# A change to a kernel

A Trainium2 kernel in raw Bass. Each change is traced through the code before it is run; then its result is given, and at the end why.

## The inputs

From the reference program:

~~~python
D_MODEL = 1024
BATCH = 1
SEQ = 512
DEPTH = 2
EPS = 1e-6
HEAD_DIM = 64
MIX_WIDTH = D_MODEL
N_GROUPS = 4
GROUP_WIDTH = MIX_WIDTH // N_GROUPS
POOL_WINDOWS = (2, 4, 8, 16)
POOL_GROUP = GROUP_WIDTH // len(POOL_WINDOWS)
SWA_Q_HEADS = GROUP_WIDTH // HEAD_DIM
SWA_KV_HEADS = 2
SWA_GQA = SWA_Q_HEADS // SWA_KV_HEADS
SWA_WINDOW = 128
SWA_BLOCK = SWA_WINDOW
CONV_WIDTH = 3
DIFF_HEADS = GROUP_WIDTH // HEAD_DIM
DIFF_QK_DIM = HEAD_DIM // 2
DIFF_V_DIM = HEAD_DIM
Q_BLOCK = 128
SPLITS = (GROUP_WIDTH,
          SWA_Q_HEADS * HEAD_DIM, SWA_KV_HEADS * HEAD_DIM, SWA_KV_HEADS * HEAD_DIM,
          GROUP_WIDTH, GROUP_WIDTH, GROUP_WIDTH,
          DIFF_HEADS * 2 * DIFF_QK_DIM, DIFF_HEADS * 2 * DIFF_QK_DIM, DIFF_HEADS * DIFF_V_DIM)
IN_PROJ_WIDTH = sum(SPLITS)
PEER_HEADS = 8
PEER_KEYS = 128
PEER_EXPERTS = PEER_KEYS * PEER_KEYS
PEER_QUERY_DIM = 256
PEER_HALF = PEER_QUERY_DIM // 2
PEER_TOPK = 16
PEER_TOKEN_BLOCK = 128
_drawn_inputs = setup_inputs
def setup_inputs(seed: int = 0) -> dict:
    key = jax.random.key(seed)
    ks = jax.random.split(key, 24)
    nrm = lambda k, shape, scale: jax.random.normal(k, shape, jnp.float32) * scale
    gain = lambda k, shape: 1.0 + 0.02 * jax.random.normal(k, shape, jnp.float32)
    L = DEPTH
    return {
        "x": nrm(ks[0], (BATCH, SEQ, D_MODEL), 1.0),
        "norm1_g": gain(ks[1], (L, D_MODEL)),
        "w_in": nrm(ks[2], (L, D_MODEL, IN_PROJ_WIDTH), D_MODEL ** -0.5),
        "w_pool": nrm(ks[3], (L, len(POOL_WINDOWS), POOL_GROUP, POOL_GROUP), POOL_GROUP ** -0.5),
        "swa_q_norm": gain(ks[4], (L, HEAD_DIM)),
        "swa_k_norm": gain(ks[5], (L, HEAD_DIM)),
        "swa_sinks": nrm(ks[6], (L, SWA_Q_HEADS), 1.0),
        "conv_w": nrm(ks[7], (L, CONV_WIDTH, GROUP_WIDTH), CONV_WIDTH ** -0.5),
        "diff_q_norm": gain(ks[8], (L, DIFF_QK_DIM)),
        "diff_k_norm": gain(ks[9], (L, DIFF_QK_DIM)),
        "lam_q1": nrm(ks[10], (L, DIFF_QK_DIM), 0.1),
        "lam_k1": nrm(ks[11], (L, DIFF_QK_DIM), 0.1),
        "lam_q2": nrm(ks[12], (L, DIFF_QK_DIM), 0.1),
        "lam_k2": nrm(ks[13], (L, DIFF_QK_DIM), 0.1),
        "out_norm_g": gain(ks[14], (L, MIX_WIDTH)),
        "w_out": nrm(ks[15], (L, MIX_WIDTH, D_MODEL), MIX_WIDTH ** -0.5),
        "norm2_g": gain(ks[16], (L, D_MODEL)),
        "w_query": nrm(ks[17], (L, D_MODEL, PEER_HEADS * PEER_QUERY_DIM), D_MODEL ** -0.5),
        "sub_keys": nrm(ks[18], (L, 2, PEER_KEYS, PEER_HALF), PEER_HALF ** -0.5),
        "peer_u": nrm(ks[19], (L, PEER_EXPERTS, D_MODEL), D_MODEL ** -0.5),
        "peer_v": nrm(ks[20], (L, PEER_EXPERTS, D_MODEL), PEER_HEADS ** -0.5),
    }
def setup_inputs(seed=0):
    import zlib
    import numpy as np
    out = dict(_drawn_inputs(seed))
    spreads = {}
    factors = {'swa_q_norm': 2.946,
     'swa_k_norm': 2.768,
     'swa_sinks': 8.0,
     'diff_q_norm': 2.854,
     'diff_k_norm': 2.723}
    for name, (base, spread) in spreads.items():
        noise = np.random.default_rng([zlib.crc32(name.encode()), seed]).standard_normal(out[name].shape)
        drawn = base * np.exp(spread * noise) if base else spread * noise
        out[name] = __import__('jax').numpy.asarray(drawn.astype(out[name].dtype))
    for name, factor in factors.items():
        out[name] = (out[name] * factor).astype(out[name].dtype)
    return out
~~~

## The kernel

This version passes the check below. Parts that the changes do not touch are left out, as marked.

~~~python
import math
from contextlib import ExitStack
from itertools import chain as chain_of
import numpy as np
import concourse.bass as bass
from concourse import mybir
DEPTH, SEQ, DM = 2, 512, 1024
P = 128
HALF = 256
TT = HALF // P
NBLK = 2 * DEPTH
KD = DM // P
EPS = 1e-6
PAD = 16
HEADS, TOPK, NKEYS = 8, 16, 128
CH = 4
CHUNKS = HEADS * TT * TOPK // CH
SLOTS = 9
NDIAG = 4
WS = 4
BIG = 3.0e38
MASK = -1.0e30
ZQB, ZKB, ZQD, ZKD = (0, 1), 2, (3, 4), (5, 6)
NORMED = 7
ZP, ZH, ZG, ZC = (7, 8), (9, 12), (10, 13), (11, 14)
NZ = 15
NV = 3
AHEAD = (4, 2)
MEANS_AT, CONV_AT = (2, 4), (6, 8)
POOL_AT = 9
WBLOCKS = NZ + NV + 8 + 16
ITEMS = 16
YORDER = (4, 5, 0, 1, 2, 3, 6, 7)
SP_G1, SP_G2, SP_OG, SP_QKG, SP_CONV, SP_SINK, SP_LAM = 0, 8, 16, 24, 31, 37, 41
SP_N = SP_LAM + 128
CC_ID, CC_O64, CC_O32, CC_DB, CC_DD, CC_IOTA, CC_INVW, CC_CORR, CC_SLI, CC_EPS, CC_ID64 = (
    0, 128, 256, 384, 640, 1152, 1168, 1170, 1202, 1206, 1207)
QUAD = 64
CC_N = CC_ID64 + QUAD
def slope(h):
    return 2.0 ** -(h + 1)
def lam_init(layer):
    return 0.8 - 0.6 * float(np.exp(-0.3 * layer))
def layout_jobs(half):
    jobs = [(("xT", t, h), "dve", None) for t in range(TT) for h in range(2)]
    for i in range(NORMED + NV):
        jobs.append((("z", i), "act", i) if i < NORMED else (("v", i - NORMED), "act", i))
        if 0 < i <= NORMED:
            jobs.append((("n", i - 1), "act", None))
    scores = lambda a: [(("s", a, k), "dve", None) for k in range(1 if a < 8 else 2)]
    ahead = AHEAD[half]
    for a in range(ahead):
        jobs += scores(a)
    for a in range(ITEMS + 1):
        if a < ITEMS:
            jobs.append((("t", a), "act", None))
            if a + ahead < ITEMS:
                jobs += scores(a + ahead)
        if a:
            jobs.append((("o", a - 1), "act", None))
# ... lines 61 to 69 left out
    for i in range(16):
        jobs.append((("q", i), "act", NZ + NV + 8 + i))
        if i % 2:
            jobs.append((("sk", 0, i // 2), "act", None))
    jobs += [(("sk", 1, h), "act", None) for h in range(HEADS)]
    return jobs
JOBS = [layout_jobs(half) for half in range(2)]
NJOBS = len(JOBS[0])
JOB_AT = [{name: n for n, (name, _, _) in enumerate(jobs)} for jobs in JOBS]
JOB_BY = {name: by for name, by, _ in JOBS[0]}
JOBS_OF = {by: sum(b == by for _, b, _ in JOBS[0]) for by in ("act", "dve")}
JOB_NTH = [{name: sum(b == by for _, b, _ in jobs[:n + 1]) for n, (name, by, _) in enumerate(jobs)} for jobs in JOBS]
W_JOB = {w: name for name, _, w in JOBS[0] if w is not None}
BANKS = 6
def work(half):
    return ([9, 6, 6] + [8] * (NORMED + NV) + [6] + [11] * 8 + [12 if half else 10] * (ITEMS - 7)
            + [10] * (8 - ITEMS + POOL_AT) + [8] * 8 + [9, 6, 6] + [8, 8, 2] * HEADS + [3] * 4)
SLICES = len(work(0))
TAIL = 3 * (HEADS - 1) + 4
def item(a, t0):
    swa = a < 8
    t, h = t0 + a % 8 // 4, a % 4
    return swa, t, h, (max(t - 1, 0) if swa else 0)
def build(nc, x_d, wall_d, small_d, consts_d, g2b_d, late_d, uv_d, out_d):
    f32, u32 = mybir.dt.float32, mybir.dt.uint32
    ALU, ACT, AX = mybir.AluOpType, mybir.ActivationFunctionType, mybir.AxisListType.X
    ctx = ExitStack()
    with ctx:
        def sb(name, *shape, dt=f32):
            return ctx.enter_context(nc.sbuf_tensor(name, [P, *shape], dt))
        def sem(name):
            return ctx.enter_context(nc.semaphore(name))
# ... lines 102 to 115 left out
        xn = yT[:, :, :].rearrange("p i t -> p (i t)").rearrange("p (t d) -> p t d", t=TT)
        scores = sb("scores", TT, 16, NKEYS)
        w = sb("w", WS, KD, P)
        small = sb("small", DEPTH, SP_N)
# ... lines 120 to 136 left out
        xc = sb("xc", DM)
        top_v = sb("top_v", 2, TOPK)
        top_i = sb("top_i", 2, TOPK, dt=u32)
        top_f = sb("top_f", 2, TOPK)
        scratch = sb("scratch", 768)
        hot = scratch[:, 0:512].rearrange("p (k a) -> p k a", a=TOPK)
        sc2 = scratch[:, 512:768].rearrange("p (c k) -> p c k", c=2)
        pool_sum = scratch[:, 0:2 * (PAD + HALF)].rearrange("p (i t) -> p i t", i=2)
        cand = sb("cand", TOPK, TOPK)
        cand2 = sb("cand2", TOPK, TOPK)
        best_v = sb("best_v", TOPK)
        best_p = sb("best_p", TOPK, dt=u32)
        pos_u = sb("pos_u", 2, TOPK, dt=u32)
        pos_f = sb("pos_f", 2, TOPK)
        ij = sb("ij", 2, TOPK)
        idx = sb("idx", 2, TOPK, dt=u32)
        neg_best = sb("neg_best", 1)
        gate_e = sb("gate_e", TOPK)
        gate_s = sb("gate_s", 2)
        gate = sb("gate", 2, TOPK)
        hdot = sb("hdot", 2, CH)
        gel = sb("gel", 2, CH)
        amp = sb("amp", 2, CH)
        diag = sb("diag", NDIAG, QUAD)
        bank = [ctx.enter_context(nc.psum_tensor(f"bank{i}", [P, 512], f32)) for i in range(BANKS)]
        ysum = ctx.enter_context(nc.psum_tensor("ysum", [P, DM], f32))
# ... lines 163 to 185 left out
        s_ge = sem("s_ge")
        s_h = sem("s_h")
        s_hlast = sem("s_hlast")
        s_gl = sem("s_gl")
        s_gate = sem("s_gate")
        s_a = sem("s_a")
        s_dg = sem("s_dg")
        s_yc = sem("s_yc")
# ... lines 194 to 196 left out
        def ready(eng, m, name):
            eng.wait_ge(s_ready, m * NJOBS + JOB_AT[m % 2][name] + 1)
        def done(eng, m, name):
            by = JOB_BY[name]
            eng.wait_ge(s_done[by], m * JOBS_OF[by] + JOB_NTH[m % 2][name])
        def bank_of(m, name):
            return bank[(m * NJOBS + JOB_AT[m % 2][name]) % BANKS]
        ident = cc[:, CC_ID:CC_ID + P]
        ones64 = cc[:, CC_O64:CC_O64 + P]
# ... lines 206 to 208 left out
        CONSTS = 16 * 2
        def zcol(layer, first):
            return small[:, layer, first:first + 1]
        def z_home(i, half):
            c = half * HALF
            if i == ZKB:
                return kB[:, c:c + HALF]
            if i in ZKD:
                return kD[:, i - ZKD[0], c:c + HALF]
            if i in ZP:
                return pT[:, i - ZP[0], PAD + c:PAD + c + HALF]
            order = ZQB + ZQD + ZH + ZG + ZC
            return zt[:, order.index(i), :]
        def head_start(mixer, ran=0):
            for _ in range(SLICES - TAIL - ran):
                next(mixer)
            return mixer
        def interleave(m, mixer, peer, first, slices_first=False):
            slices = work((m + 1) % 2) if m + 1 < NBLK else []
            rest = mixer(m + 1) if m + 1 < NBLK else iter(())
            if m == 0:
                slices = [3] * 3 + work(0)[SLICES - TAIL + 3:] + slices
                rest = chain_of(first, rest)
            ran, spent, total = 0, 0, sum(slices)
            for c in range(CHUNKS):
                if not slices_first:
                    next(peer)
                while ran < len(slices) and spent * (CHUNKS - 2) < (c + 1) * total:
                    next(rest)
                    spent += slices[ran]
                    ran += 1
                if slices_first:
                    next(peer)
            for _ in peer:
                pass
            for _ in rest:
                pass
        block = ctx.enter_context(nc.Block())
        @block.sync
        def _(sp):
# ... lines 249 to 253 left out
            def load_w(n):
                m, b = divmod(n, WBLOCKS)
                if n >= WS:
                    pm, pb = divmod(n - WS, WBLOCKS)
                    ready(sp, pm, W_JOB[pb])
                sp.dma_start(w[:, n % WS, :, :], wall_d[m // 2, b]).then_inc(s_w[n % WS], 16)
# ... lines 260 to 263 left out
            sp.dma_start(x[:, TT:, :], x_t[:, TT:, :]).then_inc(s_xrest, 16)
            for n in range(WS, NBLK * WBLOCKS):
                load_w(n)
                m, b = divmod(n, WBLOCKS)
                if m and m % 2 == 0 and b == WS:
                    ready(sp, m - 1, ("sk", 1, HEADS - 1))
                    sp.dma_start(late[:, :, :], late_d[m // 2]).then_inc(s_late, 16)
                if m and m % 2 == 0 and b == NZ + NV + 12:
                    sp.wait_ge(s_h, (m - 1) * CHUNKS + CHUNKS // 2 + 1)
                    sp.dma_start(g2b[:, :], g2b_d[m // 2]).then_inc(s_g2b, 16)
            first = SEQ // P * (DEPTH - 1)
# ... lines 275 to 292 left out
        def mixer_pe(pe, m):
            layer, half = divmod(m, 2)
            t0 = half * TT
            def start(name):
                n = m * NJOBS + JOB_AT[half][name]
                if n >= BANKS:
                    pm, pj = divmod(n - BANKS, NJOBS)
                    done(pe, pm, JOBS[pm % 2][pj][0])
                return bank_of(m, name)
            def weights(b):
                n = m * WBLOCKS + b
                pe.wait_ge(s_w[n % WS], 16 * (n // WS + 1))
                return w[:, n % WS, :, :]
            def transposes(kind, which):
                yield
                for t in range(TT):
                    pe.wait_ge(s_xn, 4 * m + which + t + 1)
                    for h in range(2):
                        ps = start((kind, t, h))
                        for k in range(4):
                            d = 4 * h + k
                            mm = nc.tensor.transpose(ps[:, k * P:(k + 1) * P], xn[:, t, d * P:(d + 1) * P], ident)
                        mm.then_inc(s_ready, 1)
                    yield
            def project(name, b):
                wt = weights(b)
                ps = start(name)
                for d in range(KD):
                    mm = nc.tensor.matmul(ps[:, 0:HALF], wt[:, d, :], xnT[:, d, :], start=d == 0, stop=d == KD - 1)
                mm.then_inc(s_ready, 1)
# ... lines 323 to 345 left out
            def sum_squares(n):
                ps = start(("y", n))
                pe.wait_ge(s_sq, 15 * m + NORMED + n + 1)
                nc.tensor.matmul(ps[:, 0:HALF], ones64, sq[:, (15 * m + NORMED + n) % 2, :], start=True, stop=True)\
                    .then_inc(s_ready, 1)
            def attn_scores(a):
                swa, t, h, k0 = item(a, t0)
                tq, keys = (t - t0) * P, slice(k0 * P, (t + 1) * P)
                for mp in range(1 if swa else 2):
                    ps = start(("s", a, mp))
                    if swa:
                        rows = slice(64 * (h // 2), 64 * (h // 2) + 64)
                        q, k = zt[rows, h % 2, tq:tq + P], kB[rows, keys]
                    else:
                        row = 64 * (h % 2) + 32 * mp
                        rows = slice(row, row + 32)
# ... lines 362 to 367 left out
            for a in range(ITEMS + 1):
# ... lines 369 to 377 left out
                if a:
                    swa, t, h, k0 = item(a - 1, t0)
                    ps = start(("o", a - 1))
                    done(pe, m, ("t", a - 1))
                    col = (h // 2) * 64 if swa else P + h * 64
                    rows = slice(64 * (h % 2), 64 * (h % 2) + 64)
                    n = t + 1 - k0
# ... lines 385 to 404 left out
            for i in range(8):
                wt = weights(NZ + NV + i)
                ps = start(("out", i))
                for t in range(TT):
                    for n, c in enumerate(YORDER):
                        if i == t == 0 and n == 6:
                            pe.wait_ge(s_nrm, 15 * m + 15)
                        mm = nc.tensor.matmul(ps[:, t * P:(t + 1) * P], yT[:, c, t * P:(t + 1) * P], wt[:, c, :],
# ... lines 413 to 417 left out
            def key_scores(t, h):
                ps = start(("sk", t, h))
                done(pe, m, ("q", 2 * h + 1))
                for k in range(2):
                    hc = 2 * h + k
                    mm = nc.tensor.matmul(ps[:, k * P:(k + 1) * P], qT[:, hc, t * P:(t + 1) * P],
                                          skt[:, k, :], start=True, stop=True)
                mm.then_inc(s_ready, 1)
            for i in range(16):
                project(("q", i), NZ + NV + 8 + i)
                yield
                if i % 2:
                    key_scores(0, i // 2)
                    yield
            for h in range(HEADS):
                key_scores(1, h)
                if h % 2:
                    yield
        def chunk_pe(pe, c):
            for j in range(CH):
                n = c * CH + j
                k = n % (HEADS * TOPK)
                if k == 0 and n:
                    pe.wait_ge(s_x, n // (HEADS * TOPK))
                pe.wait_ge(s_dg, n + 1)
                for hf in range(2):
                    for q in range(2):
                        toks, outs = (slice(QUAD * i, QUAD * (i + 1)) for i in (q, hf))
                        mm = nc.tensor.matmul(ysum[outs, q * 512:(q + 1) * 512], diag[toks, n % NDIAG, :],
                                              gather[toks, n % SLOTS, DM + hf * 512:DM + (hf + 1) * 512],
                                              start=k == 0, stop=k == HEADS * TOPK - 1)
                mm.then_inc(s_yc, 1)
        def peer_pe(pe, m):
            for c in range(CHUNKS):
                chunk_pe(pe, m * CHUNKS + c)
                yield
        @block.tensor
        def _(pe):
            first = head_start(mixer_pe(pe, 0))
            for m in range(NBLK):
                interleave(m, lambda n: mixer_pe(pe, n), peer_pe(pe, m), first, slices_first=True)
        def mixer_act(act, m):
# ... lines 460 to 462 left out
            def x_rms(which):
                for t in range(TT):
                    if m == 0 and which == 0:
                        act.wait_ge(s_xin[t], 16)
                    nc.scalar.activation(xn[:, t, :], x[:, t0 + t, :], ACT.Square, accum_out=ss[:, which + t:which + t + 1])\
                        .then_inc(s_actc, 1)
                    actc[0] += 1
                    act.wait_ge(s_actc, actc[0])
                    nc.scalar.activation(sdv[:, which + t:which + t + 1], ss[:, which + t:which + t + 1], ACT.Sqrt,
                                         bias=eps, scale=mean).then_inc(s_sd, 1)
                for _ in range(TT + 1):
                    yield
            def square(n, src):
                nn = 15 * m + n
                if nn >= 2:
                    pm, pn = divmod(nn - 2, 15)
                    ready(act, pm, ("n", pn) if pn < NORMED else ("y", pn - NORMED))
                nc.scalar.activation(sq[:, nn % 2, :], src, ACT.Square).then_inc(s_sq, 1)
            def root(name, n, width):
                nn = 15 * m + n
                ready(act, m, name)
                if nn >= 2:
                    act.wait_ge(s_nrm, nn - 1)
                nc.scalar.activation(sd[:, nn % 2, :], bank_of(m, name)[:, 0:HALF], ACT.Sqrt, bias=eps,
                                     scale=1.0 / width).then_inc(s_done["act"], 1)
            def empty(name, out, in_):
                ready(act, m, name)
                nc.scalar.activation(out, in_, ACT.Copy).then_inc(s_done["act"], 1)
            if m == 0:
                act.wait_ge(s_const, CONSTS)
            elif m == 1:
                act.wait_ge(s_xrest, 16)
            elif layer:
                act.wait_ge(s_x, 2 * m - 2)
            if m:
                ready(act, m - 1, ("x2T", TT - 1, 1))
            yield from x_rms(0)
            for i in range(NORMED + NV):
                if i < NORMED:
                    empty(("z", i), z_home(i, half), bank_of(m, ("z", i))[:, 0:HALF])
                    done(act, m, ("z", i))
                    square(i, z_home(i, half))
                else:
                    empty(("v", i - NORMED), vAll[:, t0:t0 + TT, (i - NORMED) * P:(i - NORMED + 1) * P],
                          bank_of(m, ("v", i - NORMED))[:, 0:HALF].rearrange("p (t c) -> p t c", t=TT))
                if 0 < i <= NORMED:
                    root(("n", i - 1), i - 1, 64 if i - 1 <= ZKB else 32)
                yield
            ahead = AHEAD[half]
# ... lines 512 to 515 left out
            def square_y(n):
                if n in complete:
                    complete[n]()
                square(NORMED + n, yT[:, YORDER[n], :])
            def attn_exp(a):
                swa, t, h, k0 = item(a, t0)
                s, cols = a % ahead, (t + 1 - k0) * P
                act.wait_ge(s_nb, ITEMS * m + a + 1)
                scale = (64 ** -0.5) * slope(h) if swa else (32 ** -0.5) * slope(4 + h)
                for mp in range(1 if swa else 2):
                    e = nc.scalar.activation(at[:, s, mp, 0:cols], at[:, s, mp, 0:cols], ACT.Exp,
                                             bias=st[:, s, 2 + mp:3 + mp], scale=scale,
                                             accum_out=st[:, s, 4 + mp:5 + mp])
                if swa:
# ... lines 530 to 537 left out
            for a in range(ITEMS + 1):
                if a < ITEMS:
                    swa, t, h, k0 = item(a, t0)
                    cols = (t + 1 - k0) * P
                    if half == 0 and a + ahead - 1 < ITEMS:
                        attn_exp(a + ahead - 1)
                    ready(act, m, ("t", a))
                    nc.scalar.activation(ptb[:, a % ahead, 0:cols], bank_of(m, ("t", a))[:, 0:cols], ACT.Copy)\
                        .then_inc(s_done["act"], 1)
                if a:
                    swa, t, h, k0 = item(a - 1, t0)
                    rows = slice(64 * (h % 2), 64 * (h % 2) + 64)
                    empty(("o", a - 1), yT[rows, (2 if swa else 6) + h // 2, (t - t0) * P:(t - t0 + 1) * P],
                          bank_of(m, ("o", a - 1))[rows, 0:P])
                if a < NZ - NORMED:
# ... lines 553 to 559 left out
                if a >= POOL_AT:
                    square_y(a - POOL_AT)
                if half and a + ahead < ITEMS:
                    attn_exp(a + ahead)
                yield
            for n in range(ITEMS - POOL_AT, 8):
                if n + 1 < 8:
                    square_y(n + 1)
                root(("y", n), NORMED + n, 64)
                yield
            for i in range(8):
                yield
            done(act, m, ("out", 7))
            yield from x_rms(2)
            def key_scores(t, h):
                if m:
                    act.wait_ge(s_idx, TT * HEADS * (m - 1) + HEADS * t + h + 1)
                empty(("sk", t, h), scores[:, t, 2 * h:2 * h + 2, :],
                      bank_of(m, ("sk", t, h))[:, 0:2 * NKEYS].rearrange("p (c k) -> p c k", c=2))
            for i in range(16):
                empty(("q", i), qT[:, i, :], bank_of(m, ("q", i))[:, 0:HALF])
                yield
                if i % 2:
                    key_scores(0, i // 2)
                    yield
            for h in range(HEADS):
                key_scores(1, h)
                if h % 2:
                    yield
        def gate_exp(act, g):
            act.wait_ge(s_gm, g + 1)
            nc.scalar.activation(gate_e[:, :], best_v[:, :], ACT.Exp, bias=neg_best[:, :],
                                 accum_out=gate_s[:, 0:1]).then_inc(s_ge, 1)
        def last_diagonals(act, c):
            for j in range(CH):
                n, k = c * CH + j, c % 4 * CH + j
                act.wait_ge(s_hlast, j + 1)
                nc.scalar.activation(gel[:, c % 2, j:j + 1], hdot[:, c % 2, j:j + 1], ACT.Gelu).then_inc(s_gl, 1)
                act.wait_ge(s_gl, c + j + 1)
                nc.scalar.activation(amp[:, c % 2, j:j + 1], gel[:, c % 2, j:j + 1], ACT.Copy,
                                     scale=gate[:, c // 4 % 2, k:k + 1]).then_inc(s_a, 1)
                act.wait_ge(s_a, n + 1)
                act.wait_ge(s_yc, n - NDIAG + 1)
                nc.scalar.activation(diag[:, n % NDIAG, :], ident64, ACT.Copy, scale=amp[:, c % 2, j:j + 1]).then_inc(s_dg, 1)
        def diagonals(act, c):
            act.wait_ge(s_h, c + 1)
            nc.scalar.activation(gel[:, c % 2, :], hdot[:, c % 2, :], ACT.Gelu).then_inc(s_gl, 1)
            act.wait_ge(s_gl, c + 1)
            if c % 4 == 0:
                act.wait_ge(s_gate, c // 4 + 1)
            for j in range(CH):
                k = c % 4 * CH + j
                nc.scalar.activation(amp[:, c % 2, j:j + 1], gel[:, c % 2, j:j + 1], ACT.Copy,
                                     scale=gate[:, c // 4 % 2, k:k + 1]).then_inc(s_a, 1)
            for j in range(CH):
                n = c * CH + j
                act.wait_ge(s_a, n + 1)
                if n >= NDIAG:
                    act.wait_ge(s_yc, n - NDIAG + 1)
                nc.scalar.activation(diag[:, n % NDIAG, :], ident64, ACT.Copy, scale=amp[:, c % 2, j:j + 1]).then_inc(s_dg, 1)
        def peer_act(act, m):
            for c in range(CHUNKS):
                if m * CHUNKS + c == NBLK * CHUNKS - 1:
                    last_diagonals(act, m * CHUNKS + c)
                else:
                    diagonals(act, m * CHUNKS + c)
                g = m * TT * HEADS + c // 4 + 1
                if c % 4 == 1 and g < NBLK * TT * HEADS:
                    gate_exp(act, g)
                yield
        actc = [0]
        s_actc = sem("s_actc")
        @block.scalar
        def _(act):
            mixer = mixer_act(act, 0)
            next(mixer)
            act.wait_ge(s_lsum, 1)
            nc.scalar.activation(lam_e[:, :, :], lam_s[:, :, :], ACT.Exp).then_inc(s_lexp, 1)
            first = head_start(mixer, 1)
            gate_exp(act, 0)
            for m in range(NBLK):
                interleave(m, lambda n: mixer_act(act, n), peer_act(act, m), first)
        V = nc.vector
        chained = [0]
        def chain(dve, ins):
            chained[0] += 1
            ins.then_inc(s_chain, 1)
            dve.wait_ge(s_chain, chained[0])
        def mixer_dve(dve, m):
            layer, half = divmod(m, 2)
            t0 = half * TT
            def normalise_x(which, kind, gain, rr):
                for t in range(TT):
                    dve.wait_ge(s_sd, 4 * m + which + t + 1)
                    chain(dve, V.reciprocal(rr[t], sdv[:, which + t:which + t + 1]))
                    V.tensor_scalar(xn[:, t, :], x[:, t0 + t, :], rr[t], None, ALU.mult).then_inc(s_xn, 1)
                yield
                for t in range(TT):
                    for h in range(2):
                        ready(dve, m, (kind, t, h))
                        V.tensor_tensor(
# ... lines 661 to 665 left out
            def normalise(n, tile, gain):
                nn = 15 * m + n
                done(dve, m, ("n", n) if n < NORMED else ("y", n - NORMED))
                chain(dve, V.reciprocal(sd[:, nn % 2, :], sd[:, nn % 2, :]))
                V.scalar_tensor_tensor(tile, tile, gain, sd[:, nn % 2, :], ALU.mult, ALU.mult).then_inc(s_nrm, 1)
            if m == 0:
                for t in range(TT):
                    dve.wait_ge(s_xin[t], 16)
            elif m == 1:
                dve.wait_ge(s_xrest, 16)
            elif layer:
                dve.wait_ge(s_x, 2 * m - 2)
            yield from normalise_x(0, "xT", SP_G1, [r1[:, t:t + 1] for t in range(TT)])
# ... lines 679 to 684 left out
            def attn_bias(a):
                swa, t, h, k0 = item(a, t0)
                s, cols = a % ahead, (t + 1 - k0) * P
                scale = (64 ** -0.5) * slope(h) if swa else (32 ** -0.5) * slope(4 + h)
                for mp in range(1 if swa else 2):
                    ready(dve, m, ("s", a, mp))
                    bias = cc[:, CC_DB + 256 - cols:CC_DB + 256] if swa else cc[:, CC_DD + 512 - cols:CC_DD + 512]
                    V.tensor_tensor_reduce(out=at[:, s, mp, 0:cols], in0=bank_of(m, ("s", a, mp))[:, 0:cols], in1=bias,
                                           scale=1.0, scalar=-BIG, op0=ALU.add, op1=ALU.max,
                                           accum_out=st[:, s, mp:mp + 1]).then_inc(s_done["dve"], 1)
                done(dve, m, ("s", a, 0 if swa else 1))
                if swa:
                    chain(dve, V.tensor_scalar(st[:, s, 0:1], st[:, s, 0:1], scale, None, ALU.mult))
                    chain(dve, V.tensor_tensor(st[:, s, 0:1], st[:, s, 0:1],
                                               small[:, layer, SP_SINK + h:SP_SINK + h + 1], ALU.max))
                    V.tensor_scalar(st[:, s, 2:3], st[:, s, 0:1], -1.0, None, ALU.mult).then_inc(s_nb, 1)
                else:
                    V.tensor_scalar(st[:, s, 2:4], st[:, s, 0:2], -scale, None, ALU.mult).then_inc(s_nb, 1)
            def attn_weights(a):
                swa, t, h, k0 = item(a, t0)
                s, cols = a % ahead, (t + 1 - k0) * P
                dve.wait_ge(s_ex, ITEMS * m + a + 1)
                if swa:
                    chain(dve, V.tensor_tensor(st[:, s, 7:8], st[:, s, 4:5], st[:, s, 6:7], ALU.add))
                    chain(dve, V.reciprocal(st[:, s, 8:9], st[:, s, 7:8]))
                    V.tensor_scalar(at[:, s, 0, 0:cols], at[:, s, 0, 0:cols], st[:, s, 8:9], None, ALU.mult)\
                        .then_inc(s_pw, 1)
                else:
                    chain(dve, V.reciprocal(st[:, s, 8:10], st[:, s, 4:6]))
                    chain(dve, V.tensor_tensor(st[:, s, 10:11], st[:, s, 9:10], neg_lam[:, layer:layer + 1], ALU.mult))
# ... lines 715 to 718 left out
            def pool_tile(j):
                done(dve, m, ("z", ZP[j]))
                src = pT[:, j, c0:c0 + PAD + HALF]
                for lv in range(2 + 2 * j):
# ... lines 723 to 732 left out
                    if half == 0:
                        chain(dve, V.tensor_tensor(pd[rows, j, 0:PAD], dst[rows, PAD:2 * PAD],
                                                   cc[rows, CC_CORR + PAD * j:CC_CORR + PAD * (j + 1)], ALU.mult))
                        chain(dve, V.scalar_tensor_tensor(
                            pd[rows, j, 0:PAD], pd[rows, j, 0:PAD], cc[rows, CC_INVW + j:CC_INVW + j + 1],
                            pT[rows, j, PAD + c0:PAD + c0 + PAD], ALU.mult, ALU.subtract))
                    first = PAD if half == 0 else 0
                    e = V.scalar_tensor_tensor(pd[rows, j, first:HALF], dst[rows, PAD + first:PAD + HALF],
                                               cc[rows, CC_INVW + j:CC_INVW + j + 1],
                                               pT[rows, j, PAD + c0 + first:PAD + c0 + HALF], ALU.mult, ALU.subtract)
                    if part:
                        e.then_inc(s_pd, 1)
                        dve.wait_ge(s_pd, 2 * m + j + 1)
                    else:
                        chain(dve, e)
            def conv_tile(j):
                done(dve, m, ("z", ZC[j]))
                hh, gg, cg = (z_home(z[j], half) for z in (ZH, ZG, ZC))
                yc = yT[:, 4 + j, :]
                chain(dve, V.tensor_tensor(cT[:, j, PAD + c0:PAD + c0 + HALF], cg, hh, ALU.mult))
                tap = [cT[:, j, PAD + c0 - 2 + k:PAD + c0 - 2 + k + HALF] for k in range(3)]
                wc = [zcol(layer, SP_CONV + 2 * k + j) for k in range(3)]
                chain(dve, V.tensor_scalar(yc, tap[0], wc[0], None, ALU.mult))
                chain(dve, V.scalar_tensor_tensor(yc, tap[1], wc[1], yc, ALU.mult, ALU.add))
                chain(dve, V.scalar_tensor_tensor(yc, tap[2], wc[2], yc, ALU.mult, ALU.add))
                V.tensor_tensor(yc, yc, gg, ALU.mult).then_inc(s_cv, 1)
            def normalise_y(n):
                normalise(NORMED + n, yT[:, YORDER[n], :], zcol(layer, SP_OG + YORDER[n]))
# ... lines 761 to 764 left out
            for a in range(ITEMS + 1):
                if half == 0 and a + 1 < ITEMS:
                    attn_weights(a + 1)
                if a + ahead < ITEMS:
                    ready(dve, m, ("t", a))
                    attn_bias(a + ahead)
                if a in MEANS_AT:
                    pool_tile(MEANS_AT.index(a))
                if a in CONV_AT:
                    conv_tile(CONV_AT.index(a))
                if half and a + 1 < ITEMS:
                    attn_weights(a + 1)
                if a > POOL_AT:
                    normalise_y(a - POOL_AT - 1)
                yield
            for n in range(ITEMS - POOL_AT, 8):
                normalise_y(n)
                yield
            for i in range(8):
                ready(dve, m, ("out", i))
                V.tensor_tensor(x[:, t0:t0 + TT, i * P:(i + 1) * P],
                                bank_of(m, ("out", i))[:, 0:HALF].rearrange("p (t c) -> p t c", t=TT),
                                x[:, t0:t0 + TT, i * P:(i + 1) * P], ALU.add).then_inc(s_done["dve"], 1)
                yield
            done(dve, m, ("out", 7))
            yield from normalise_x(2, "x2T", SP_G2, [r2[:, t0 + t:t0 + t + 1] for t in range(TT)])
            for i in range(3 * HEADS + 4):
                yield
        def top16(dve, vals, spare, tv, ti):
            chain(dve, V.max(tv[:, 0:8], vals))
            V.max_index(ti[:, 0:8], tv[:, 0:8], vals)
            chain(dve, V.match_replace(spare, tv[:, 0:8], vals, -BIG))
            chain(dve, V.max(tv[:, 8:16], spare))
            chain(dve, V.max_index(ti[:, 8:16], tv[:, 8:16], spare))
        def route_keys(dve, m, head):
            t, h = divmod(head, HEADS)
            done(dve, m, ("sk", t, h))
            for c in range(2):
                top16(dve, scores[:, t, 2 * h + c, :], sc2[:, c, :], top_v[:, c, :], top_i[:, c, :])
            V.tensor_copy(top_f[:, :, :], top_i[:, :, :])
            chain(dve, V.tensor_tensor(cand[:, :, :], top_v[:, 0, :].unsqueeze(2).to_broadcast([P, TOPK, TOPK]),
                                       top_v[:, 1, :].unsqueeze(1).to_broadcast([P, TOPK, TOPK]), ALU.add))
        def route_experts(dve, m, head):
            g = m * TT * HEADS + head
            flat = lambda c: c[:, :, :].rearrange("p a b -> p (a b)")
            if g:
                dve.wait_ge(s_ge, g)
            top16(dve, flat(cand), flat(cand2), best_v, best_p)
            V.tensor_scalar(neg_best[:, :], best_v[:, 0:1], -1.0, None, ALU.mult).then_inc(s_gm, 1)
            V.tensor_scalar(pos_u[:, 0, :], best_p[:, :], 4, None, ALU.logical_shift_right)
            chain(dve, V.tensor_scalar(pos_u[:, 1, :], best_p[:, :], 15, None, ALU.bitwise_and))
            chain(dve, V.tensor_copy(pos_f[:, :, :], pos_u[:, :, :]))
            both = [P, 2 * TOPK, TOPK]
            chain(dve, V.tensor_tensor(
                hot[:, :, :], pos_f[:, :, :].rearrange("p c k -> p (c k)").unsqueeze(2).to_broadcast(both),
                cc[:, CC_IOTA:CC_IOTA + TOPK].unsqueeze(1).to_broadcast(both), ALU.is_equal))
            hot4 = hot[:, :, :].rearrange("p (c k) a -> p c k a", c=2)
            chain(dve, V.tensor_tensor(hot4, hot4, top_f[:, :, :].unsqueeze(2).to_broadcast([P, 2, TOPK, TOPK]), ALU.mult))
            chain(dve, V.tensor_reduce(ij[:, :, :].rearrange("p c k -> p (c k)"), hot[:, :, :], AX, ALU.add))
            V.scalar_tensor_tensor(idx[:, g % 2, :], ij[:, 0, :], float(NKEYS), ij[:, 1, :], ALU.mult, ALU.add)\
                .then_inc(s_idx, 1)
        def route_gate(dve, m, head):
            g = m * TT * HEADS + head
            dve.wait_ge(s_ge, g + 1)
            if g >= 2:
                dve.wait_ge(s_a, (g - 1) * TOPK)
            chain(dve, V.reciprocal(gate_s[:, 1:2], gate_s[:, 0:1]))
            V.tensor_scalar(gate[:, g % 2, :], gate_e[:, :], gate_s[:, 1:2], None, ALU.mult).then_inc(s_gate, 1)
        def peer_dve(dve, m):
            layer = m // 2
            def add_tile(tg):
                dve.wait_ge(s_yc, (tg + 1) * HEADS * TOPK)
                t = tg % (SEQ // P)
                for q in range(2):
                    for hf in range(2):
                        toks, outs = (slice(QUAD * i, QUAD * (i + 1)) for i in (q, hf))
                        part = x[toks, t, hf * 512:(hf + 1) * 512]
                        e = V.tensor_tensor(part, ysum[outs, q * 512:(q + 1) * 512], part, ALU.add)
                        if q == hf == 1:
                            e.then_inc(s_x, 1)
            per_tile = CHUNKS // TT
            for c in range(CHUNKS):
                cg = m * CHUNKS + c
                t = (m % 2) * TT + c // per_tile
                head = c // 4
                if c % per_tile == 0:
                    if c == 0:
                        done(dve, m, ("out", 7))
                        dve.wait_ge(s_g2b, 16 * (layer + 1))
                    chain(dve, V.scalar_tensor_tensor(xc[:, :], x[:, t, :], r2[:, t:t + 1], g2b[:, :],
                                                      ALU.mult, ALU.mult))
                if cg >= 2:
                    dve.wait_ge(s_gl, cg - 1)
                for j in range(CH):
                    n = cg * CH + j
                    dve.wait_ge(s_g[n % SLOTS], 16 * (n // SLOTS + 1))
                    e = V.tensor_tensor_reduce(out=gather[:, n % SLOTS, 0:DM], in0=gather[:, n % SLOTS, 0:DM],
                                               in1=xc[:, :], scale=1.0, scalar=0.0, op0=ALU.mult, op1=ALU.add,
                                               accum_out=hdot[:, cg % 2, j:j + 1])
                    if cg == NBLK * CHUNKS - 1:
                        e.then_inc(s_hlast, 1)
                    elif j == CH - 1:
                        e.then_inc(s_h, 1)
                if c % per_tile == 0 and cg:
                    add_tile(cg // per_tile - 1)
                nm, nh = divmod(m * TT * HEADS + head + 1, TT * HEADS)
                if nm < NBLK:
                    if c % 4 == 0:
                        route_keys(dve, nm, nh)
                    elif c % 4 == 1:
                        route_experts(dve, nm, nh)
                    elif c % 4 == 3:
                        route_gate(dve, nm, nh)
                yield
            if m == NBLK - 1:
                add_tile(m * TT + 1)
        @block.vector
        def _(dve):
            V.memset(pT[:, :, 0:PAD], 0.0).then_inc(s_prep, 1)
            V.memset(cT[:, :, 0:PAD], 0.0).then_inc(s_prep, 1)
            dve.wait_ge(s_const, CONSTS)
            for layer in range(DEPTH):
                lam = small[:, layer, SP_LAM:SP_LAM + 128].rearrange("p (a b k) -> p a b k", a=2, b=2)
                chain(dve, V.tensor_tensor(lam_t[:, layer, :, :], lam[:, :, 0, :], lam[:, :, 1, :], ALU.mult))
            V.tensor_reduce(lam_s[:, :, :], lam_t[:, :, :, :], AX, ALU.add).then_inc(s_lsum, 1)
            mixer = mixer_dve(dve, 0)
            for _ in range(3):
                next(mixer)
            for layer in range(DEPTH):
                for n, i in enumerate(ZQB + ZQD):
                    gcol = zcol(layer, SP_QKG + i)
                    chain(dve, V.tensor_tensor(gcol, gcol, cc[:, CC_SLI + n:CC_SLI + n + 1], ALU.mult))
                og = small[:, layer, SP_OG + 6:SP_OG + 8]
                chain(dve, V.tensor_scalar(og, og, 1.0 - lam_init(layer), None, ALU.mult))
            dve.wait_ge(s_lexp, 1)
            for layer in range(DEPTH):
                chain(dve, V.tensor_tensor(neg_lam[:, layer:layer + 1], lam_e[:, layer, 1:2], lam_e[:, layer, 0:1],
                                           ALU.subtract))
                chain(dve, V.tensor_scalar(neg_lam[:, layer:layer + 1], neg_lam[:, layer:layer + 1],
                                           -lam_init(layer), None, ALU.add))
            first = head_start(mixer, 3)
            route_keys(dve, 0, 0)
            route_experts(dve, 0, 0)
            route_gate(dve, 0, 0)
            for m in range(NBLK):
                interleave(m, lambda n: mixer_dve(dve, n), peer_dve(dve, m), first)
def columns():
    a, qb, kb, vb, h, b, c, qd, kd, vd = np.cumsum([0, 256, 256, 128, 128, 256, 256, 256, 256, 256])
    r = np.arange
    heads = lambda first, hs: np.concatenate([first + 64 * h + r(64) for h in hs])
    tiles = [heads(qb, (0, 2)), heads(qb, (1, 3)), kb + r(128), qd + r(128), qd + 128 + r(128),
             kd + r(128), kd + 128 + r(128), vb + r(128), vd + r(128), vd + 128 + r(128),
             a + r(128), a + 128 + r(128)]
    for j in range(2):
        tiles += [first + 128 * j + r(128) for first in (h, b, c)]
    return np.concatenate(tiles)
def layout_weights(w_in, w_out, w_query):
    both = np.concatenate([w_in[:, :, columns()], w_out, w_query], axis=2)
    tiled = both.reshape(DEPTH, KD, P, WBLOCKS, P)
    return np.ascontiguousarray(tiled.transpose(0, 3, 2, 1, 4))
def layout_small(i):
    out = np.zeros((P, DEPTH, SP_N), np.float32)
    for l in range(DEPTH):
        s = out[:, l]
        s[:, SP_G1:SP_G1 + 8] = i["norm1_g"][l].reshape(8, P).T
        s[:, SP_G2:SP_G2 + 8] = i["norm2_g"][l].reshape(8, P).T
        s[:, SP_OG:SP_OG + 8] = i["out_norm_g"][l].reshape(8, P).T
        for n, name in enumerate(["swa_q_norm"] * 2 + ["swa_k_norm"] + ["diff_q_norm"] * 2 + ["diff_k_norm"] * 2):
            g = i[name][l]
            s[:, SP_QKG + n] = np.tile(g, P // g.size)
        for k in range(3):
            for j in range(2):
                s[:, SP_CONV + 2 * k + j] = i["conv_w"][l, k, j * P:(j + 1) * P]
        s[:, SP_SINK:SP_SINK + 4] = i["swa_sinks"][l][None]
        s[:, SP_LAM:SP_LAM + 128] = np.concatenate([i[n][l] for n in ("lam_q1", "lam_k1", "lam_q2", "lam_k2")])[None]
    return out
def layout_consts():
    c = np.zeros((P, CC_N), np.float32)
# ... lines 943 to 949 left out
    c[:, CC_DD:CC_DD + 512] = np.where(dist >= 0, -dist * math.sqrt(32), MASK)
    c[:, CC_IOTA:CC_IOTA + TOPK] = np.arange(TOPK)[None]
    for j in range(2):
        for part in range(2):
# ... lines 954 to 962 left out
    c[:, CC_ID64:CC_ID64 + QUAD] = q % QUAD == np.arange(QUAD)[None]
    return c
def kernel(**inputs):
    import concourse.bacc as bacc
# ... lines 967 to 984 left out
    aps = [nc.dram_tensor(n, a.shape, mybir.dt.from_np(a.dtype), kind="ExternalInput").ap() for n, a in arrays.items()]
    out = nc.dram_tensor("y_out", (SEQ, DM), mybir.dt.float32, kind="ExternalOutput").ap()
    build(nc, *aps[:6], aps[6:], out)
    r = run(nc, [arrays], core_ids=[0])
    return r.results[0]["y_out"].reshape(1, SEQ, DM)
~~~

## The check

Each version is built for the chip and then run in the instruction-level simulator with its race detector on. The run must end, and the outputs must be finite and agree with the reference within bounds. A version can fail by a data race, a semaphore race, a deadlock, NaN or inf, wrong values, a read of memory that it has not written, or a refusal by the build. The simulator fills memory that was never written with NaN and refuses most reads of bytes that still belong to an earlier tile.

## Change 1, to the kernel above

~~~diff
--- before.py
+++ after.py
@@ -13,7 +13,8 @@
 EPS = 1e-6
 PAD = 16
 HEADS, TOPK, NKEYS = 8, 16, 128
-CH = 4
+CH = 2
+PH = TOPK // CH
 CHUNKS = HEADS * TT * TOPK // CH
 SLOTS = 9
 NDIAG = 4
@@ -592,12 +593,12 @@
                                  accum_out=gate_s[:, 0:1]).then_inc(s_ge, 1)
         def last_diagonals(act, c):
             for j in range(CH):
-                n, k = c * CH + j, c % 4 * CH + j
+                n, k = c * CH + j, c % PH * CH + j
                 act.wait_ge(s_hlast, j + 1)
                 nc.scalar.activation(gel[:, c % 2, j:j + 1], hdot[:, c % 2, j:j + 1], ACT.Gelu).then_inc(s_gl, 1)
                 act.wait_ge(s_gl, c + j + 1)
                 nc.scalar.activation(amp[:, c % 2, j:j + 1], gel[:, c % 2, j:j + 1], ACT.Copy,
-                                     scale=gate[:, c // 4 % 2, k:k + 1]).then_inc(s_a, 1)
+                                     scale=gate[:, c // PH % 2, k:k + 1]).then_inc(s_a, 1)
                 act.wait_ge(s_a, n + 1)
                 act.wait_ge(s_yc, n - NDIAG + 1)
                 nc.scalar.activation(diag[:, n % NDIAG, :], ident64, ACT.Copy, scale=amp[:, c % 2, j:j + 1]).then_inc(s_dg, 1)
@@ -605,12 +606,12 @@
             act.wait_ge(s_h, c + 1)
             nc.scalar.activation(gel[:, c % 2, :], hdot[:, c % 2, :], ACT.Gelu).then_inc(s_gl, 1)
             act.wait_ge(s_gl, c + 1)
-            if c % 4 == 0:
-                act.wait_ge(s_gate, c // 4 + 1)
+            if c % PH == 0:
+                act.wait_ge(s_gate, c // PH + 1)
             for j in range(CH):
-                k = c % 4 * CH + j
+                k = c % PH * CH + j
                 nc.scalar.activation(amp[:, c % 2, j:j + 1], gel[:, c % 2, j:j + 1], ACT.Copy,
-                                     scale=gate[:, c // 4 % 2, k:k + 1]).then_inc(s_a, 1)
+                                     scale=gate[:, c // PH % 2, k:k + 1]).then_inc(s_a, 1)
             for j in range(CH):
                 n = c * CH + j
                 act.wait_ge(s_a, n + 1)
@@ -623,8 +624,8 @@
                     last_diagonals(act, m * CHUNKS + c)
                 else:
                     diagonals(act, m * CHUNKS + c)
-                g = m * TT * HEADS + c // 4 + 1
-                if c % 4 == 1 and g < NBLK * TT * HEADS:
+                g = m * TT * HEADS + c // PH + 1
+                if c % PH == 2 and g < NBLK * TT * HEADS:
                     gate_exp(act, g)
                 yield
         actc = [0]
@@ -796,11 +797,12 @@
             chain(dve, V.match_replace(spare, tv[:, 0:8], vals, -BIG))
             chain(dve, V.max(tv[:, 8:16], spare))
             chain(dve, V.max_index(ti[:, 8:16], tv[:, 8:16], spare))
-        def route_keys(dve, m, head):
+        def route_keys(dve, m, head, c):
             t, h = divmod(head, HEADS)
             done(dve, m, ("sk", t, h))
-            for c in range(2):
-                top16(dve, scores[:, t, 2 * h + c, :], sc2[:, c, :], top_v[:, c, :], top_i[:, c, :])
+            top16(dve, scores[:, t, 2 * h + c, :], sc2[:, c, :], top_v[:, c, :], top_i[:, c, :])
+            if c == 0:
+                return
             V.tensor_copy(top_f[:, :, :], top_i[:, :, :])
             chain(dve, V.tensor_tensor(cand[:, :, :], top_v[:, 0, :].unsqueeze(2).to_broadcast([P, TOPK, TOPK]),
                                        top_v[:, 1, :].unsqueeze(1).to_broadcast([P, TOPK, TOPK]), ALU.add))
@@ -811,6 +813,8 @@
                 dve.wait_ge(s_ge, g)
             top16(dve, flat(cand), flat(cand2), best_v, best_p)
             V.tensor_scalar(neg_best[:, :], best_v[:, 0:1], -1.0, None, ALU.mult).then_inc(s_gm, 1)
+        def route_index(dve, m, head):
+            g = m * TT * HEADS + head
             V.tensor_scalar(pos_u[:, 0, :], best_p[:, :], 4, None, ALU.logical_shift_right)
             chain(dve, V.tensor_scalar(pos_u[:, 1, :], best_p[:, :], 15, None, ALU.bitwise_and))
             chain(dve, V.tensor_copy(pos_f[:, :, :], pos_u[:, :, :]))
@@ -846,7 +850,7 @@
             for c in range(CHUNKS):
                 cg = m * CHUNKS + c
                 t = (m % 2) * TT + c // per_tile
-                head = c // 4
+                head = c // PH
                 if c % per_tile == 0:
                     if c == 0:
                         done(dve, m, ("out", 7))
@@ -869,11 +873,13 @@
                     add_tile(cg // per_tile - 1)
                 nm, nh = divmod(m * TT * HEADS + head + 1, TT * HEADS)
                 if nm < NBLK:
-                    if c % 4 == 0:
-                        route_keys(dve, nm, nh)
-                    elif c % 4 == 1:
+                    if c % PH < 2:
+                        route_keys(dve, nm, nh, c % PH)
+                    elif c % PH == 2:
                         route_experts(dve, nm, nh)
-                    elif c % 4 == 3:
+                    elif c % PH == 3:
+                        route_index(dve, nm, nh)
+                    elif c % PH == 6:
                         route_gate(dve, nm, nh)
                 yield
             if m == NBLK - 1:
@@ -903,8 +909,10 @@
                 chain(dve, V.tensor_scalar(neg_lam[:, layer:layer + 1], neg_lam[:, layer:layer + 1],
                                            -lam_init(layer), None, ALU.add))
             first = head_start(mixer, 3)
-            route_keys(dve, 0, 0)
+            route_keys(dve, 0, 0, 0)
+            route_keys(dve, 0, 0, 1)
             route_experts(dve, 0, 0)
+            route_index(dve, 0, 0)
             route_gate(dve, 0, 0)
             for m in range(NBLK):
                 interleave(m, lambda n: mixer_dve(dve, n), peer_dve(dve, m), first)
~~~

### Trace

1. Hunks in order.
 a) `CH = 2`, new `PH = TOPK // CH` = 8. `CHUNKS` goes from 8·2·16/4 = 64 to 128. `hdot`, `gel` and `amp` become [2, 2]; `CHUNKS` feeds `interleave`, the `g2b` load and `per_tile`.
 b) `last_diagonals`: `k` and the `gate` slot come from `PH`.
 c) `diagonals`: the same, and the `s_gate` wait falls every 8 chunks.
 d) `peer_act`: `gate_exp` moves to `c % PH == 2`.
 e) `route_keys` handles one `c` per call: `top_v`, `top_i`, `sc2`; `top_f` and `cand` on the second call.
 f) `route_experts` is split and `route_index` is new: `best_p`, `pos_u`, `hot`, `ij`, `idx`, `s_idx`.
 g) `peer_dve`: `head = c // PH`, with phases 0, 1, 2, 3 and 6.
 h) The DVE prologue calls the split functions in order.

2. Hunks b and c. For c = 0, `k` is 0, 1; for c = 7, 14, 15; for c = 8, `gate` slot 1 with `k` = 0, 1. The last chunk is 511: n = 1022, 1023, `k` = 14, 15, slot 63 % 2 = 1. Its `s_gate` wait was passed at chunk 504. The `s_gl` wait `c + j + 1` is 512, then 513, after 511 earlier increments. These indices agree.

3. Does halving `CH` expose `amp[:, c % 2]`, since the `s_yc` waits of chunk c-1 reach only piece 2c-5, while chunk c-2 holds diagonals 2c-4 and 2c-3? The reader and the writer are both ACTIVATEs. The Trainium skill's PSUM page calls the ScalarE queue strict FIFO, and before the new `amp` write ACT waits `s_gl >= c + 1` on a Gelu issued after those diagonals. The reuse is covered by that wait.

4. `hdot` slot reuse: DVE waits `s_gl >= cg - 1`, the Gelu of chunk cg-2. `gate` slot reuse: `s_a >= (g - 1) * TOPK` counts pieces rather than chunks. For g = 2, at chunk 14, it asks for 16, the pieces of chunks 0 to 7. Both hold.

5. Hunks e and f: what lives across slices? `top_v[:, 0]` and `top_i[:, 0]` are written in phase 0 and read in phase 1; `cand` lives from 1 to 2, `best_p` from 2 to 3, `top_f` from 1 to 3. Each is a tensor of its own. `hot` and `sc2` share `scratch` with `pool_sum` (columns 0 to 543), but both are filled and consumed inside one call with chained waits. The middle lines of `pool_tile` are left out; its printed end waits on `s_pd` or chains. No value is kept in `scratch` across a yield by the new code.

6. `best_v` and `neg_best`: `route_experts` of g waits `s_ge >= g`, and ACT's `gate_exp(g)` waits `s_gm >= g + 1` after its chunk of phase 2. `route_gate` in phase 6 waits `s_ge >= g + 1`. ACT reaches `gate_exp` once `s_h` for the phase-2 chunk has come, and DVE raises that before `route_experts`. No cycle here.

7. Now the pacing in `interleave`, which depends on `CHUNKS`. `work` has 3+10+1+8+9+1+8+3+24+4 = 71 slices. `TAIL` is 25, so the head start runs 46. Where is ACT after 46? Printed yields ahead of `q` number 3+10+17+1+8+3 = 42, then 24+4 after, 70 in all. Block m = 2 calls `next(rest)` 71 times, which would raise StopIteration on a generator of only 70 yields. At least one yield therefore sits in the left-out lines before the attention loop (a yield in the loop would count 17 times), giving 43 before `q` 0. Steps 44, 45, 46 are `q` 0, `q` 1, `("sk", 0, 0)`. The next three slices are `q` 2, `q` 3 and `("sk", 0, 1)`.

8. The total for m = 0: `[3] * 3` is 9, `work(0)[49:]` is 6·18 + 12 = 120, and `work(1)` is 21+80+6+88+108+10+64+21+144+12 = 554. Sum: 683.

9. Passing code at c = 0: the condition is `spent * 62 < 683`. Values 0, 3, 6, 9 pass (9·62 = 558) and 17 stops, so four slices run, `("sk", 0, 1)` among them. Changed code: `spent * 126 < 683`. 0 passes; 3 gives 378 and passes; 6 gives 756 and stops. Two slices run, `q` 2 and `q` 3 only.

10. Does anything need `("sk", 0, 1)` in chunk 0? DVE at m = 0, c = 0 computes two `hdot` columns and brings `s_h` to 1. Then `nm, nh = divmod(0 + 0 + 1, 16)` = (0, 1), `c % PH < 2`, and `route_keys(dve, 0, 1, 0)` begins with `done(dve, m, ("sk", t, h))` for (0, 1). Only ACT's `empty(("sk", 0, 1), ...)` brings `s_done["act"]` to that count.

11. ACT in the same stretch: chunk 0 waits `s_h >= 1`, met. The first `s_gate` wait is met by the prologue. It emits diagonals 0 and 1, then slices `q` 2 and `q` 3. At c = 1, with `slices_first` False, `next(peer)` comes before any slice: `act.wait_ge(s_h, 2)`. The slice holding `("sk", 0, 1)` stands behind that wait on ACT's queue.

12. Can `s_h` reach 2? Its next increment is DVE's chunk 1, `e.then_inc(s_h, 1)`, which follows the `done` wait of step 10 on DVE's queue. No other printed line raises it. PE does not break the cycle: at c = 1 it may fill the bank for `("sk", 0, 1)` and raise `s_ready`, but emptying it belongs to ACT. DVE waits for ACT's third slice, and ACT waits for DVE's second chunk.

13. Remaining places, briefly. At the block end DVE needs `("sk", 0, 0)` of m+1 at chunk 120; it ends near 416/554 = 0.75 of the work, while ACT has passed 120/126, so that closes. The `g2b` wait becomes `(m - 1) * 128 + 65`, past the first chunk of the second tile, where `xc` is last built. The gather issue lines are left out and settle nothing here.

14. Weighing: buffers, indices and semaphore counts of the split routing hold. The pacing fails on every schedule, in the first chunk of block 0, before any output is stored. The forecast is a hang between the DVE wait on `s_done["act"]` and the ACT wait on `s_h >= 2`.

Verdict before the run: it deadlocks (chance of passing: 3 in 100).

### Result

The version deadlocked.

~~~text
DeadlockException: Deadlock detected!
simulate(): machine quiescent with 55 timeline(s) still parked — deadlock:
  core 0 I-126: parked on SemWait { wait: SyncWait { sync_type: semaphore, id: 110, ant_name: Some("s_ready"), wait_mode: sem_ge_imm, wait_value: Some(115), wait_reg: None }, receive_overhead_ns: 0 }
  core 0 I-13373: parked on SemWait { wait: SyncWait { sync_type: semaphore, id: 137, ant_name: Some("s_h"), wait_mode: sem_ge_imm, wait_value: Some(2), wait_reg: None }, receive_overhead_ns: 8 }
  core 0 I-20744: parked on SemWait { wait: SyncWait { sync_type: semaphore, id: 111, ant_name: Some("s_done_act"), wait_mode: sem_ge_imm, wait_value: Some(73), wait_reg: None }, receive_overhead_ns: 7 }
[cut]
~~~

## Trying a fix

Steps 9 to 12 found it. The parked `s_h >= 2` is ACT entering chunk 1; `s_done_act >= 73` is DVE's `done` for `("sk", 0, 1)` in chunk 0. The `s_ready >= 115` line fits a later weight load, a follower; the message is cut. The key wait is moved to chunk 1.

~~~diff
--- before.py
+++ after.py
@@ -626,5 +626,5 @@
                     diagonals(act, m * CHUNKS + c)
                 g = m * TT * HEADS + c // PH + 1
-                if c % PH == 2 and g < NBLK * TT * HEADS:
+                if c % PH == 3 and g < NBLK * TT * HEADS:
                     gate_exp(act, g)
                 yield
@@ -874,11 +874,11 @@
                 nm, nh = divmod(m * TT * HEADS + head + 1, TT * HEADS)
                 if nm < NBLK:
-                    if c % PH < 2:
-                        route_keys(dve, nm, nh, c % PH)
-                    elif c % PH == 2:
+                    if c % PH in (1, 2):
+                        route_keys(dve, nm, nh, c % PH - 1)
+                    elif c % PH == 3:
                         route_experts(dve, nm, nh)
-                    elif c % PH == 3:
+                    elif c % PH == 4:
                         route_index(dve, nm, nh)
-                    elif c % PH == 6:
+                    elif c % PH == 7:
                         route_gate(dve, nm, nh)
                 yield
~~~

The first key wait now follows the increment of `s_h` to 2, and in iteration 1 the pacing admits the third slice, since 6 * 126 = 756 is below 2 * 683 = 1366. `route_gate` in phase 7 still precedes the `s_gate` wait of the next phase 0, and keeps a chained wait before `xc` is rebuilt. Later keys have slack: the next block's first is needed at chunk 121. The main risk is the gather lines left out, which take `idx` one chunk later. Chance of passing: 84 in 100.

The patched version passed the check.

The passing run bears out that asking for the keys of head 1 in chunk 0 closed the cycle: asked for in chunk 1, the same wait is met. The patched version was not run on a chip. The patch cures the fault and keeps the split routing. It gives up the early phases: keys, experts and index each come one chunk later. The move of `route_gate` from phase 6 to 7 was not run alone. Lowering the `[3] * 3` costs in `interleave`, so that the third slice falls after chunk 0, is another possible mend; it was not run.

## Why change 1 failed

The rule comes from the code: each engine's queue is in order, so a wait may not need work that stands behind another engine's wait for an increment that this engine issues only after its own wait. Before the change, the factor `CHUNKS - 2` was 62, and four slices ran after chunk 0, the needed one among them. A chip would hang too, by the same waits; not run.

The trace in hindsight. The forecast was right, and steps 9 to 12 decided it. Recounted, the sums 120, 554 and 683 and the 46-slice head start hold. Step 7 inferred a yield in left-out lines of `mixer_act`; `work(0)` places `("sk", 0, 1)` at the same slice, and the parked waits agree. The deadlocked run did not test the rest of step 14, "buffers, indices and semaphore counts of the split routing hold", past chunk 0; the patched version passed with the same buffers and counts, its phases moved. The trace also never looked at the `xc` rewrite at a tile start: in change 1 phase 7 has no routing call whose chained wait would follow the reads of `xc`. The patched version puts `route_gate` there, so whether the checker objects without it was not run.

To carry over. When a change alters the number of chunks that pace interleaved streams, recount which slices each engine has issued before each cross-engine wait. Check that the awaited slice does not stand behind a wait that needs work which the waiting engine issues later.
